# Output projection: residual blocks added through PSUM copies and accumulating DMAs, with retimed prefetch and look-ahead rates

A Trainium2 kernel in Tile, reviewed for correctness before it was run.

## The reference

~~~python
import math
import jax, jax.numpy as jnp
from jax import lax
import numpy as np
D_MODEL = 2048
BATCH = 1
SEQ = 512
DEPTH = 1
MIX_WIDTH = D_MODEL
ATTN_HEAD_DIM = 64
ATTN_WIDTH = MIX_WIDTH // 2
ATTN_HEADS = ATTN_WIDTH // ATTN_HEAD_DIM
DILATION_PATTERNS = ((128, 1), (512, 4), (2048, 16))
QBLK = 128
GLA_WIDTH = MIX_WIDTH - ATTN_WIDTH
GLA_HEADS = 4
GLA_KEY_WIDTH = GLA_WIDTH // 2
GLA_HEAD_DK = GLA_KEY_WIDTH // GLA_HEADS
GLA_HEAD_DV = GLA_WIDTH // GLA_HEADS
GLA_GATE_RANK = 16
GLA_GATE_TAU = 16.0
GLA_CHUNK = 64
FFN_HIDDEN = -(-(8 * D_MODEL) // (3 * 256)) * 256
REL_BUCKETS = 32
REL_MAX_DISTANCE = 1024
NORM_EPS = 1e-6
IN_SIZES = (ATTN_WIDTH, ATTN_WIDTH, ATTN_WIDTH,
            GLA_KEY_WIDTH, GLA_KEY_WIDTH, GLA_WIDTH, GLA_WIDTH, 2 * GLA_GATE_RANK)
IN_WIDTH = 3 * ATTN_WIDTH + 2 * GLA_KEY_WIDTH + 2 * GLA_WIDTH + 2 * GLA_GATE_RANK
kernel_name = "hybrid_dilated_attn_gla_encoder_layer"
def rmsnorm(x, w):
    x32 = x.astype(jnp.float32)
    y = x32 * lax.rsqrt(jnp.mean(x32 * x32, axis=-1, keepdims=True) + NORM_EPS)
    return y.astype(x.dtype) * w
def _t5_bucket(rel):
    nb = REL_BUCKETS // 2
    ret = np.where(rel > 0, nb, 0)
    n = np.abs(rel)
    max_exact = nb // 2
    large = max_exact + (np.log(np.maximum(n, 1) / max_exact)
                         / math.log(REL_MAX_DISTANCE / max_exact)
                         * (nb - max_exact)).astype(np.int64)
    large = np.minimum(large, nb - 1)
    return (ret + np.where(n < max_exact, n, large)).astype(np.int32)
def _band_layout(L, radius, dilation):
    nb = -(-L // QBLK)
    span = QBLK + 2 * radius
    key_idx = np.arange(nb)[:, None] * QBLK + np.arange(span)[None, :]
    kpos = key_idx - radius
    qpos = np.arange(nb)[:, None] * QBLK + np.arange(QBLK)[None, :]
    off = kpos[:, None, :] - qpos[:, :, None]
    valid = (np.abs(off) <= radius) & (kpos[:, None, :] >= 0) & (kpos[:, None, :] < L)
    bucket = _t5_bucket(off[0] * dilation)
    return nb, key_idx, valid, bucket
def _from_sub(t, L, S):
    B, H, r = t.shape[:3]
    rest = t.shape[5:]
    t = t.reshape((B, H, r, -1) + rest)[:, :, :, :L]
    t = jnp.swapaxes(t, 2, 3)
    return t.reshape((B, H, S) + rest)
def dilated_window_attention(q, k, v, rel_table, window, dilation):
    B, H, S, Dh = q.shape
    L = S // dilation
    R = (window // 2) // dilation
    nb, key_idx, valid, bucket = _band_layout(L, R, dilation)
    Lp = nb * QBLK
    def to_sub(t):
        return t.reshape(B, H, L, dilation, Dh).transpose(0, 1, 3, 2, 4)
    zpad = ((0, 0), (0, 0), (0, 0))
    qs = jnp.pad(to_sub(q), zpad + ((0, Lp - L), (0, 0)))
    ks = jnp.pad(to_sub(k), zpad + ((R, Lp - L + R), (0, 0)))
    vs = jnp.pad(to_sub(v), zpad + ((R, Lp - L + R), (0, 0)))
    qb = qs.reshape(B, H, dilation, nb, QBLK, Dh)
    kb = ks[:, :, :, key_idx]
    vb = vs[:, :, :, key_idx]
    bias = jnp.transpose(rel_table[bucket].astype(jnp.float32), (2, 0, 1))
    logits = (jnp.einsum('bhrnqd,bhrnkd->bhrnqk', qb, kb).astype(jnp.float32)
              * (Dh ** -0.5) + bias[None, :, None, None])
    logits = jnp.where(valid[None, None, None], logits, -1e30)
    m = jnp.max(logits, axis=-1, keepdims=True)
    p = jnp.exp(logits - m)
    s = jnp.sum(p, axis=-1, keepdims=True)
    o = jnp.einsum('bhrnqk,bhrnkd->bhrnqd', p, vb.astype(jnp.float32)) / s
    lse = (m + jnp.log(s))[..., 0]
    return _from_sub(o, L, S), _from_sub(lse, L, S)
def mixture_of_dilations(q, k, v, rel_table):
    outs, lses = [], []
    for window, dilation in DILATION_PATTERNS:
        o, l = dilated_window_attention(q, k, v, rel_table, window, dilation)
        outs.append(o)
        lses.append(l)
    w = jax.nn.softmax(jnp.stack(lses, axis=0), axis=0)
    out = sum(w[i][..., None] * outs[i] for i in range(len(outs)))
    return out
def gla_causal(q, k, v, log_a):
    B, H, S, Dk = q.shape
    Dv = v.shape[-1]
    n = S // GLA_CHUNK
    qc = q.astype(jnp.float32).reshape(B, H, n, GLA_CHUNK, Dk)
    kc = k.astype(jnp.float32).reshape(B, H, n, GLA_CHUNK, Dk)
    vc = v.astype(jnp.float32).reshape(B, H, n, GLA_CHUNK, Dv)
    G = jnp.cumsum(log_a.astype(jnp.float32).reshape(B, H, n, GLA_CHUNK, Dk), axis=-2)
    q_in = qc * jnp.exp(G)
    k_in = kc * jnp.exp(-G)
    tril = jnp.tril(jnp.ones((GLA_CHUNK, GLA_CHUNK), jnp.float32))
    A = jnp.einsum('bhncd,bhnjd->bhncj', q_in, k_in) * tril
    intra = jnp.einsum('bhncj,bhnjv->bhncv', A, vc)
    G_last = G[..., -1:, :]
    k_end = kc * jnp.exp(G_last - G)
    U = jnp.einsum('bhnjd,bhnjv->bhndv', k_end, vc)
    decay = jnp.exp(G_last[..., 0, :])
    def step(state, inp):
        dec, u = inp
        return state * dec[..., None] + u, state
    _, S_prev = lax.scan(step, jnp.zeros((B, H, Dk, Dv), jnp.float32),
                         (jnp.moveaxis(decay, 2, 0), jnp.moveaxis(U, 2, 0)))
    S_prev = jnp.moveaxis(S_prev, 0, 2)
    inter = jnp.einsum('bhncd,bhndv->bhncv', q_in, S_prev)
    return (intra + inter).reshape(B, H, S, Dv)
def _heads(t, n_heads):
    B, S, W = t.shape
    return t.reshape(B, S, n_heads, W // n_heads).transpose(0, 2, 1, 3)
def _merge_heads(t):
    B, H, S, Dh = t.shape
    return t.transpose(0, 2, 1, 3).reshape(B, S, H * Dh)
def setup_inputs(seed: int = 0) -> dict:
    key = jax.random.key(seed)
    ks = jax.random.split(key, 16)
    f32 = jnp.float32
    nrm = lambda k, shape, scale: jax.random.normal(k, shape, f32) * scale
    return {
        "x": nrm(ks[0], (BATCH, SEQ, D_MODEL), 1.0),
        "attn_norm_w": 1.0 + nrm(ks[1], (DEPTH, D_MODEL), 0.02),
        "w_in": nrm(ks[2], (DEPTH, D_MODEL, IN_WIDTH), D_MODEL ** -0.5),
        "rel_bias_table": nrm(ks[3], (REL_BUCKETS, ATTN_HEADS), 0.3),
        "gla_gate_w_fwd": nrm(ks[4], (DEPTH, GLA_GATE_RANK, GLA_KEY_WIDTH), GLA_GATE_RANK ** -0.5),
        "gla_gate_b_fwd": nrm(ks[5], (DEPTH, GLA_KEY_WIDTH), 0.1),
        "gla_gate_w_bwd": nrm(ks[6], (DEPTH, GLA_GATE_RANK, GLA_KEY_WIDTH), GLA_GATE_RANK ** -0.5),
        "gla_gate_b_bwd": nrm(ks[7], (DEPTH, GLA_KEY_WIDTH), 0.1),
        "gla_norm_w": 1.0 + nrm(ks[8], (DEPTH, GLA_WIDTH), 0.02),
        "w_out": nrm(ks[9], (DEPTH, MIX_WIDTH, D_MODEL), MIX_WIDTH ** -0.5),
        "ffn_norm_w": 1.0 + nrm(ks[10], (DEPTH, D_MODEL), 0.02),
        "w_gate": nrm(ks[11], (DEPTH, D_MODEL, FFN_HIDDEN), D_MODEL ** -0.5),
        "w_up": nrm(ks[12], (DEPTH, D_MODEL, FFN_HIDDEN), D_MODEL ** -0.5),
        "w_down": nrm(ks[13], (DEPTH, FFN_HIDDEN, D_MODEL), FFN_HIDDEN ** -0.5),
        "final_norm_w": 1.0 + nrm(ks[14], (D_MODEL,), 0.02),
    }
def reference(x, attn_norm_w, w_in, rel_bias_table, gla_gate_w_fwd, gla_gate_b_fwd,
              gla_gate_w_bwd, gla_gate_b_bwd, gla_norm_w, w_out, ffn_norm_w,
              w_gate, w_up, w_down, final_norm_w):
    split_idx = []
    acc = 0
    for size in IN_SIZES[:-1]:
        acc += size
        split_idx.append(acc)
    for l in range(DEPTH):
        h = rmsnorm(x, attn_norm_w[l])
        proj = h @ w_in[l]
        aq, ak, av, gq, gk, gv, gr, glr = jnp.split(proj, split_idx, axis=-1)
        attn = mixture_of_dilations(_heads(aq, ATTN_HEADS), _heads(ak, ATTN_HEADS),
                                    _heads(av, ATTN_HEADS), rel_bias_table)
        attn_out = _merge_heads(attn).astype(x.dtype)
        lr_f, lr_b = glr[..., :GLA_GATE_RANK], glr[..., GLA_GATE_RANK:]
        log_a_f = jax.nn.log_sigmoid((lr_f @ gla_gate_w_fwd[l] + gla_gate_b_fwd[l])
                                     .astype(jnp.float32)) / GLA_GATE_TAU
        log_a_b = jax.nn.log_sigmoid((lr_b @ gla_gate_w_bwd[l] + gla_gate_b_bwd[l])
                                     .astype(jnp.float32)) / GLA_GATE_TAU
        qh = _heads(gq, GLA_HEADS) * (GLA_HEAD_DK ** -0.5)
        kh = _heads(gk, GLA_HEADS)
        vh = _heads(gv, GLA_HEADS)
        fwd = gla_causal(qh, kh, vh, _heads(log_a_f, GLA_HEADS))
        flip = lambda t: jnp.flip(t, axis=2)
        bwd = flip(gla_causal(flip(qh), flip(kh), flip(vh), flip(_heads(log_a_b, GLA_HEADS))))
        o = fwd + bwd
        o = o * lax.rsqrt(jnp.mean(o * o, axis=-1, keepdims=True) + NORM_EPS)
        gla_out = (_merge_heads(o).astype(x.dtype) * gla_norm_w[l]) * jax.nn.silu(gr)
        mixed = jnp.concatenate([attn_out, gla_out], axis=-1) @ w_out[l]
        x = x + mixed
        h = rmsnorm(x, ffn_norm_w[l])
        x = x + (jax.nn.silu(h @ w_gate[l]) * (h @ w_up[l])) @ w_down[l]
    return rmsnorm(x, final_norm_w)
_drawn_inputs = setup_inputs
def setup_inputs(seed=0):
    import zlib
    import numpy as np
    out = dict(_drawn_inputs(seed))
    spreads = {}
    factors = {'attn_norm_w': 2.99,
     'gla_gate_b_fwd': 4.355,
     'gla_gate_b_bwd': 4.477,
     'gla_norm_w': 6.885,
     'ffn_norm_w': 4.142,
     'final_norm_w': 7.755,
     'rel_bias_table': 2.748}
    for name, (base, spread) in spreads.items():
        noise = np.random.default_rng([zlib.crc32(name.encode()), seed]).standard_normal(out[name].shape)
        drawn = base * np.exp(spread * noise) if base else spread * noise
        out[name] = __import__('jax').numpy.asarray(drawn.astype(out[name].dtype))
    for name, factor in factors.items():
        out[name] = (out[name] * factor).astype(out[name].dtype)
    return out
~~~

## The kernel before

This version passed the check below.

Parts that the change does not touch are left out, as marked.

~~~python
import math
from collections import deque
import numpy as np
import concourse.bass as bass
from concourse import mybir
F32 = mybir.dt.float32
F32R = mybir.dt.float32r
U32 = mybir.dt.uint32
AF = mybir.ActivationFunctionType
OP = mybir.AluOpType
PSUM = bass.MemoryType.PSUM
DRAM = bass.MemoryType.DRAM
P = 128
D = 2048
S = 512
KT = D // P
NH = 16
DH = 64
NG = 4
FF = 5632
EPS = 1e-6
TAU = 16.0
BIG = 1e30
LINE = 1024
BIASW = 896
KEEP_X, KEEP_F, MOST_4 = 5, 2, 18
C_AQ, C_AK, C_AV = 0, 1024, 2048
C_GQ, C_GK, C_GV, C_GR, C_LR = 3072, 3584, 4096, 5120, 6144
# ... lines 29 to 59 left out
class Slots:
    def __init__(self, pool, n, cols, prefix):
        self.pool, self.cols, self.prefix = pool, cols, prefix
        self.free = deque(range(n))
        self.count = 0
    def get(self, dt=F32, shape=None):
# ... lines 66 to 69 left out
        s.t = self.pool.tile(
# ... lines 71 to 86 left out
def layer(nc, tc, x, attn_norm_w, w_in, rel_table, gw_f, gb_f, gw_b, gb_b, gla_norm_w, w_out,
# ... lines 88 to 93 left out
    with tc.manual_schedule(), \
            tc.tile_pool(name="cst", bufs=1) as cst, \
            tc.tile_pool(name="s2", bufs=1, reuse_waits="tile") as p2, \
            tc.tile_pool(name="s4", bufs=1, reuse_waits="tile") as p4, \
            tc.tile_pool(name="dr", bufs=1, space=DRAM) as dr, \
            tc.tile_pool(name="ps", bufs=1, space=PSUM, reuse_waits="tile") as pp:
        s2 = Slots(p2, N2, 512, "a")
        s4 = Slots(p4, N4, 1024, "b")
        ps = Slots(pp, 8, 512, "ps")
        def hilo(keep=0):
            if len(s2.free) >= 2 + keep and (len(s2.free) >= 2 * len(s4.free) or not s4.free):
                return s2.get(F32R), s2.get(F32R)
            return s4.pair()
        def side_by_side(src, keep, copy=None):
            sub = lambda o, x_, y_: dve.tensor_tensor(o, x_, y_, op=OP.subtract)
            if len(s2.free) < 2 + keep:
                o = s4.get(F32R, [P, 2, 512])
# ... lines 111 to 119 left out
        idn = cst.tile([P, P], F32, name="idn")
        wrow1 = cst.tile([16, P], F32, name="wrow1")
        wrow2 = cst.tile([32, P], F32, name="wrow2")
        wcol = cst.tile([P, 48], F32, name="wcol")
        masks = cst.tile([P, 2, P], U32, name="masks")
        small = cst.tile([P, 96], F32, name="small")
        small2 = cst.tile([P, 24], F32, name="small2")
        warm = cst.tile([P, P], F32, name="warm")
        ss1 = cst.tile([P, 20], F32, name="ss1")
        tabx = cst.tile([33, NH], F32, name="tabx")
        W_ATT, W_FFN, W_GLA, B_F, B_B = 0, 16, 32, 40, 44
        def tables(name):
            if state["set"] != name:
                state["set"] = name
                act.preload_act_table_set(name)
        EXP_LN, SILU = "natural_log_exp_and_others", "silu_and_others"
        state = {"credit": 0.0, "set": None, "ahead": 0.0, "big": 0}
        class Stream:
            def __init__(self):
# ... lines 139 to 172 left out
            def split(self, upto):
                self.rests(len(self.halves))
                end = len(self.halves) if self.until is None else 2 * self.until
                while self.n_conv < min(upto, end):
                    h = self.halves[self.n_conv]
                    if self.n_dma <= h[0]:
                        self.load()
                    raw = self.pieces[h[0]][1]
                    r = raw.t[:, h[1] * 512:(h[1] + 1) * 512]
                    if self.big is not None and self.n_conv >= self.big and len(s4.free) > 3:
                        h[2], h[3] = s4.pair()
                    else:
# ... lines 185 to 187 left out
                    self.n_conv += 1
                    if not self.lag:
                        self.rests(self.n_conv)
        st = Stream()
        AHEAD = 3
        def piece512(w, col, kt):
# ... lines 194 to 196 left out
            for i, (wi, c) in enumerate(ws):
                src = wi[kt * P:(kt + 2) * P, c:c + n].rearrange("(k p) c -> p k c", p=P)
                segs.append((src, lambda t, i=i, n=n: t.rearrange("p (k c) -> p k c", k=2)[:, :, i * n:(i + 1) * n]))
            return segs
        def piece256(w, col, kt):
            src = w[kt * P:(kt + 4) * P, col:col + 256].rearrange("(k p) c -> p k c", p=P)
            return [(src, lambda t: t.rearrange("p (k c) -> p k c", k=4))]
        side = deque()
        urgent = deque()
# ... lines 206 to 211 left out
                    urgent.popleft()
        def run_side(n):
            credit = n
            run_urgent()
            while side and credit > 0:
                try:
                    next(side[0])
                    credit -= 1
                except StopIteration:
                    side.popleft()
        def drain():
            while urgent or side:
                run_side(1)
        jobs = []
        class Job:
            fine = False
            lead = staticmethod(lambda i: AHEAD)
            drop = None
            between = None
            tail = None
            banks = None
            ahead = 0.0
        def job(kind, pieces, kts, acts, evac, rate=0.0, before=None, start=None, limit=None):
            j = Job()
            j.kind, j.kts, j.acts, j.evac, j.rate, j.before, j.start, j.limit = \
                kind, kts, acts, evac, rate, before, start, limit
            j.first = len(st.halves)
            st.add(pieces)
            j.n = len(st.halves) - j.first
            jobs.append(j)
            return j
        def run_job(j):
            if j.start:
                j.start()
            if j.limit:
                st.limit = j.limit
            banks = j.banks or [ps.get() for _ in range(4)]
            per = len(j.kts) // j.n
            for i in range(j.n):
                if j.before and j.tail is None:
                    j.before(i)
                st.load()
                st.split(j.first + i + (min(AHEAD, i + 1) if j.between and i else 1 if j.between else j.lead(i)) +
                         (0 if j.tail is None else max(0, 4 * (4 * j.tail + i - 3) // 3)))
                if j.tail is not None:
                    j.before(i)
                st.lag = j.fine
                st.rests(j.first + i + 1)
                _, _, wh, wl = st.halves[j.first + i]
                ks = j.kts[i * per:(i + 1) * per]
                for b in range(4):
                    if j.between:
                        j.between(i, b)
                    for s_, k in enumerate(ks):
# ... lines 266 to 271 left out
                            mm(o, wh.t[:, c], xh.t, start=first, stop=False)
                            mm(o, wh.t[:, c], xl.t, start=False, stop=False)
                            mm(o, wl.t[:, c], xh.t, start=False, stop=last)
                        else:
                            n = 512 // per
                            o = banks[b].t[:, 0:n]
                            c = slice(b * P, (b + 1) * P)
                            w = slice(s_ * n, (s_ + 1) * n)
                            on = bool(j.banks)
                            mm(o, xh.t[:, c], wh.t[:, w], start=first and not on, stop=False, skip_group_check=on)
                            mm(o, xh.t[:, c], wl.t[:, w], start=False, stop=False, skip_group_check=on)
                            mm(o, xl.t[:, c], wh.t[:, w], start=False, stop=last, skip_group_check=on)
                    if j.fine and b < 3:
                        state["credit"] += j.rate / 4
                        if state["credit"] >= 1:
                            state["credit"] -= 1
                            run_side(1)
                put(wh, wl)
                if j.drop:
                    for k in ks:
                        j.drop(k)
                state["ahead"] += j.ahead
                while state["ahead"] >= 1:
                    state["ahead"] -= 1
                    next(state["sums"], None)
                if i < j.n - 1:
                    state["credit"] += j.rate / 4 if j.fine else j.rate
                    n = int(state["credit"])
                    state["credit"] -= n
                    run_side(n)
            j.evac(banks)
        def rstd_of(*a):
            for _ in rstd_parts(*a):
                pass
        def rstd_parts(ss, n, r, scale, t):
            m, q = t
            dve.tensor_scalar(m, ss, scale, EPS, op0=OP.mult, op1=OP.add)
            yield
            tables(EXP_LN)
            act.activation(q, m, AF.Ln)
            act.activation(r, q, AF.Exp, scale=-0.5)
            yield
            dve.tensor_tensor(q, r, r, op=OP.mult)
# ... lines 315 to 317 left out
        def rows_of(rstd):
            b = ps.get()
            for t in range(4):
                mm(b.t[:, t * P:(t + 1) * P], rstd[:, t:t + 1].to_broadcast([P, P]), idn,
                   start=True, stop=True)
            s = s2.get()
            act.copy(s.t, b.t)
            put(b)
            return s
        def weighted(tiles, k, wc, f):
            b = ps.get()
            for t in range(4):
                pe.transpose(b.t[:, t * P:(t + 1) * P], tiles[t].t[:, (k % 4) * P:(k % 4 + 1) * P], idn)
# ... lines 331 to 358 left out
        def prep(k):
            w = wcol[:, W_ATT + k:W_ATT + k + 1]
            q, odd = divmod(k, 2)
            b = ps.get()
            for t in range(4):
                pe.transpose(b.t[:, t * P:(t + 1) * P], x_block(k, t), idn)
            hi, lo = hT[k] = s4.pair()
            if not odd:
                fB[q] = s4.get(F32, [P, 2, 512])
            f = fB[q].t[:, odd]
# ... lines 369 to 386 left out
        def block_sums(f, t13, t24):
            a, z = slice(0, 256), slice(256, 512)
            sub = lambda o, x_, y_: dve.tensor_tensor(o, x_, y_, op=OP.subtract)
            sub(t13[:, a], f[:, 0, a], f[:, 0, z])
            sub(t13[:, z], f[:, 1, z], f[:, 0, z])
# ... lines 392 to 425 left out
        line = dr.tile([NH, LINE], F32, name="line")
        biast = {}
        QK = {}
        VS = {}
# ... lines 430 to 451 left out
        qkd = dr.tile([8, P, 1024], F32, name="qkd")
        vd = dr.tile([8, P, 1024], F32, name="vd")
# ... lines 454 to 505 left out
        AT, PT, OT = {}, {}, {}
# ... lines 507 to 509 left out
        UNITS = 4 * NH
# ... lines 511 to 531 left out
        def att_exp(u):
            L = AT[u]
# ... lines 534 to 653 left out
        G = {}
# ... lines 655 to 705 left out
        gqd = dr.tile([4, P, 512], F32, name="gqd")
        gfd = dr.tile([2, P, 1024], F32, name="gfd")
        gvd = dr.tile([4, P, 1024], F32, name="gvd")
# ... lines 709 to 729 left out
        def evac_gv(pr):
            def f(banks):
                for t in range(4):
# ... lines 733 to 739 left out
                    if t % 2:
                        pool.dma_start(out=gvd[2 * pr + t // 2], in_=v.t.rearrange("p b c -> p (b c)"))
                        put(v)
                if pr == 0:
# ... lines 744 to 746 left out
        grd = dr.tile([4, P, 1024], F32, name="grd")
# ... lines 748 to 781 left out
        def gla(h):
            r3 = lambda s: s.t.rearrange("p (b c) -> p b c", c=P)
            fb = (slice(None), slice(None, None, -1))
            cols = small2 if h % 2 else small[:, 68:92]
# ... lines 786 to 788 left out
            for d in range(2):
                z = ps.get()
                mm(z.t, G["gw"][d].t[:, h * P:(h + 1) * P], G["lr"].t, start=True, stop=True)
                zs.append(z)
            if h == NG - 1:
# ... lines 794 to 796 left out
            for d in range(2):
# ... lines 798 to 802 left out
                act.activation(l.t, l.t, AF.Ln, bias=1.0)
                dve.tensor_scalar(m.t, zs[d].t, bcol, 0.0, op0=OP.add, op1=OP.min)
                put(zs[d])
                las.append((m, l))
# ... lines 807 to 851 left out
            yield
            centre(1)
            yield
            times(0)
            exps(1)
            yield
            times(1)
            if h % 2 == 0:
                load_gv(h // 2)
            yield
            yield
            for _ in range(2 if h == 0 else 0):
                yield
            put(gq.pop(h), gk.pop(h))
            if h == NG - 1:
                put(*G["res"])
            T, kt = [], []
            for d in range(2):
                T.append(s2.get())
                pool.memset(T[d].t, 0.0)
            for d in range(2):
                a, tr = ps.get(), ps.get()
                for b in range(4):
                    c = slice(b * P, (b + 1) * P)
                    pe.transpose(tr.t[:, c], ks[d].t[:, c], idn)
                for b in range(4):
                    c = slice(b * P, (b + 1) * P)
                    mm(a.t[:, c], ks[d].t[:, c], qs[d].t[:, c], start=True, stop=True)
                put(ks[d])
                yield
                dve.copy_predicated(r3(T[d]), masks[:, d:d + 1, :].to_broadcast([P, 4, P]),
                                    a.t.rearrange("p (b c) -> p b c", c=P))
                put(a)
                kk = s2.get()
                act.copy(kk.t, tr.t)
                put(tr)
                kt.append(kk)
            yield
            dve.tensor_tensor(T[0].t, T[0].t, T[1].t, op=OP.add)
            put(T[1])
            v = [gv[h // 2][b // 2].t[:, b % 2, (h % 2) * 256:(h % 2 + 1) * 256] for b in range(4)]
            S_ = [{}, {}]
            orders = ((0, 1, 2), (3, 2, 1))
            uss, stts = [], []
            def sums(d):
                us = [ps.get() for _ in range(2)]
                for n, b in enumerate(orders[d]):
                    mm(us[n // 2].t[:, (n % 2) * 256:(n % 2 + 1) * 256], kt[d].t[:, b * P:(b + 1) * P], v[b],
                       start=True, stop=True)
                put(kt[d])
                uss.append(us)
# ... lines 903 to 925 left out
            chain(1)
            os_ = [ps.get() for _ in range(2)]
            def states(d):
                for b in range(4):
                    if b in S_[d]:
                        mm(os_[b // 2].t[:, b % 2 * 256:(b % 2 + 1) * 256], qs[d].t[:, b * P:(b + 1) * P], S_[d][b],
                           start=False, stop=d == (b < 3), skip_group_check=True)
            for b in range(4):
                mm(os_[b // 2].t[:, b % 2 * 256:(b % 2 + 1) * 256], T[0].t[:, b * P:(b + 1) * P], v[b],
                   start=b % 2 == 0, stop=False, skip_group_check=True)
            states(0)
            yield
# ... lines 938 to 949 left out
            yield
            for part in rstd_parts(ss, 4, rs, 1.0 / 256, (cols[:, 16:20], cols[:, 20:24])):
                yield
            for i in range(2):
# ... lines 954 to 959 left out
            for i in range(2):
                tr = ps.get()
                for b in range(4):
                    pe.transpose(tr.t[:, b * P:(b + 1) * P],
                                 on.t[:, b, i * P:(i + 1) * P], idn)
                o = s2.get()
                dve.scalar_tensor_tensor(o.t, tr.t, wcol[:, W_GLA + 2 * h + i:W_GLA + 2 * h + i + 1],
                                         gate[h][1 - i].t if h < 2 else gate[h][1 - i].t[:, 1 - i],
                                         op0=OP.mult, op1=OP.mult)
                put(tr)
                gout[2 * h + i] = o
            g = gate.pop(h)
# ... lines 972 to 975 left out
        def spin(n):
            b = ps.get()
            for _ in range(n):
                mm(b.t[:, 0:P], warm, warm, start=True, stop=True)
            put(b)
        def start0():
# ... lines 982 to 1005 left out
            bias_loads(sp)
            b = ps.get(F32, [P, 16])
            pe.transpose(b.t, wrow1, idn[0:16, 0:16])
            dve.tensor_copy(wcol[:, 0:16], b.t)
# ... lines 1010 to 1023 left out
        def before0(i):
# ... lines 1025 to 1028 left out
            if i == 10:
                b = ps.get(F32, [P, 32])
                pe.transpose(b.t, wrow2, idn[0:32, 0:32])
                dve.tensor_copy(wcol[:, 16:48], b.t)
# ... lines 1033 to 1039 left out
            if i in (5, 7, 10, 14):
                put(*xt.pop((5, 7, 10, 14).index(i)))
        def job_av(half, **kw):
            return job("B", [piece512(w_in, C_AV + half * 512, k) for k in range(0, KT, 2)], list(range(KT)), acts_h,
                       evac_av(half), rate=1.0, **kw)
        def before_front(i):
            if i >= 9:
# ... lines 1047 to 1049 left out
            if i == 14:
                fr.split(0)
        job_av(0, before=before0, start=start0, limit=3).between = between0
        st.big = len(st.halves)
        job_av(1, before=before_front)
        st.until = len(st.pieces)
        def gstart():
            side.append(slow(low_rank()))
            side.append(attention())
        def before_first(i):
            if i == 1:
                urgent.appendleft(load_qk(0))
            if i == 4:
                load_v(0)
            if i == 7:
                fr.late()
        n_front = len(jobs)
        RATES = (3.1, 4.0)
        APART = 12
        seg = [(w_in, C_GQ + 256), (w_in, C_GK + 256)]
        job("A", [piece512(seg, None, k) for k in range(0, KT, 2)], list(range(KT)), acts_h,
            evac_gqk, rate=RATES[0], start=gstart, before=before_first, limit=3)
        for pr in range(2):
            j = job("B", [piece512(w_in, C_GV + pr * 512, k) for k in range(0, KT, 2)], list(range(KT)), acts_h,
                    evac_gv(pr), rate=RATES[0],
                    before=(lambda i: load_gates() if i == 12 else None) if pr else None)
        j.drop = lambda k: put(*hT.pop(k))
        x1 = {}
        xd = dr.tile([16, P, 512], F32, name="xd")
        gd = dr.tile([FF // 256, P, 1024], F32, name="gd")
        def load_res(c):
            x1[c] = []
            for _ in range(2):
                o = s4.get(F32, [P, 2, 512])
                for i in range(2):
                    v = Slot()
                    v.t, v.f, v.i, v.home = o.t[:, i], o.t[:, i], o.i, None if i else s4
                    x1[c].append(v)
            for t in range(4):
                pool.dma_start(out=x1[c][t].t, in_=x[t * P:(t + 1) * P, c * 512:(c + 1) * 512])
        NP = KT // 2
        xs = {}
        def half_split(src, n=512):
            if n == 512:
                if state["big"] < MOST_4:
                    state["big"] += 1
                    hi, lo = s4.pair()
                else:
                    hi, lo = s2.get(F32R), s2.get(F32R)
                return (hi, lo), hi.t, lo.t, hi.f
            o = s2.get(F32R, [P, 2, 256])
            return (o,), o.t[:, 0], o.t[:, 1], o.f[:, 0]
        def pair_operands(q, f):
            t_ = s4.get(F32, [P, 2, 512])
            t13, t24 = t_.t[:, 0], t_.t[:, 1]
            block_sums(f.t, t13, t24)
            yield
            x_ = {}
            o = s2.get(F32R, [P, 2, 256])
            act.copy(o.t[:, 0], f.t[:, 0, 0:256])
            dve.tensor_tensor(o.t[:, 1], f.t[:, 0, 0:256], o.f[:, 0], op=OP.subtract)
            x_["B11"] = o.t
            slots = [o]
            more, (x_["B21"], x_["B22"]) = side_by_side(f.t[:, 1], 99)
            slots += more
            put(f)
            yield
            more, (x_["T2"], x_["T4"]) = side_by_side(t24, 99 if q < 4 else KEEP_F)
            slots += more
            yield
            more, (x_["T1"], x_["T3"]) = side_by_side(t13, 99 if q < 4 else KEEP_F)
            slots += more
            put(t_)
            yield
            xs[q] = dict(x_, slots=slots)
        def evac_out(c, part=False):
            def f(banks):
                for t in range(4):
                    dve.tensor_tensor(x1[c][t].t, x1[c][t].t, banks[t].t, op=OP.add)
                    put(banks[t])
                if not part:
                    urgent.append(rest())
            def rest():
                yield
                for t in range(4):
                    squares(c, t, x1[c], ss2)
                    pool.dma_start(out=xd[4 * c + t], in_=x1[c][t].t)
                if c == 3:
                    dve.tensor_reduce(sum2, ss2.rearrange("p (t c) -> p t c", c=4), op=OP.add,
                                      axis=mybir.AxisListType.X)
                    rstd_of(sum2, 4, rstd2, 1.0 / D, scr)
                fs_ = {}
                for q in (2 * c, 2 * c + 1):
                    fs_[q] = s4.get(F32, [P, 2, 512])
                    for k in range(2):
                        weighted(x1[c], 2 * q + k, W_FFN, fs_[q].t[:, k])
                    yield
                put(*x1.pop(c))
                if c == 3:
                    rb[2] = rows_of(rstd2)
                for q in (2 * c, 2 * c + 1):
                    yield from pair_operands(q, fs_.pop(q))
            return f
        def before_out(c):
            def f(i):
                run_urgent()
                if c == 1 and i in (0, 2):
                    ff.sums(ff.n_sums, halves=True)
                if c >= 2:
                    i += 8 * (c - 2)
                    if i >= 6:
                        ff.most = 3 if i < 9 else 5
                        ff.load()
                    if i in (9, 11, 14):
                        ff.sums(ff.n_sums, halves=True)
                    if i in (13, 15):
                        ff.split((i - 13) // 2)
            return f
        def start_out(c):
            def f():
                if c == 1:
                    put(rb.pop(1))
                if c != 1:
                    load_res(c)
            return f
        def drop_mix(k):
            put(*mixh.pop(k))
        def job_out(c, a, z, evac, **kw):
            return job("B", [piece512(w_out, c * 512, k) for k in range(a, z, 2)], list(range(a, z)),
                       lambda k: mixh[k], evac, limit=3, **kw)
        def load_first(i):
            if i == 12:
                ff.most = 2
                ff.load()
        for c in (1, 2, 3):
            job_out(c, 0, 8, evac_out(c, True), rate=RATES[1], start=start_out(c),
                    before=(lambda i: load_res(1) if i == 3 else None) if c == 1 else None)
        n_in = len(jobs)
        jobs[n_front + 2].lead = lambda i: AHEAD + (i > 11) + (i > 13)
        j = job_out(0, 0, KT, evac_out(0), rate=RATES[1], start=start_out(0), before=load_first)
        for j in jobs[n_front:]:
            j.fine = True
        j.drop = lambda k: drop_mix(k) if k < 8 else None
        for j in jobs[n_front + 3:]:
            j.lead = lambda i: AHEAD + 4
        for c in (1, 2, 3):
            j = job_out(c, 8, KT, evac_out(c), rate=1.0, before=before_out(c))
        j.drop = drop_mix
        n_out = len(jobs) - 1
        class Blocks:
            def begin(self, seq, a, n):
                self.seq, self.n = seq, len(seq)
                self.shape = lambda k: [P, a, k, n]
                self.raw, self.S, self.sets = {}, {}, {}
                self.n_load = self.n_sums = 0
                self.most = 3
            def load(self):
                while self.n_load < self.n and len(self.raw) < self.most and s4.free:
                    r = self.raw[self.n_load] = s4.get(F32, self.shape(4))
                    self.read(self.n_load, r)
                    self.n_load += 1
            def read(self, i, r):
                w, k, n_kt, col, n = self.source(*self.seq[i])
                sp.dma_start(out=r.t.rearrange("p a b c -> p (a b c)").rearrange("p (k c) -> p k c", k=n_kt),
                             in_=w[k * P:(k + n_kt) * P, col:col + n].rearrange("(k p) c -> p k c", p=P))
            def sums(self, i, halves=False):
                if i != self.n_sums or i >= self.n:
                    return
                self.n_sums += 1
                if i not in self.raw:
                    self.load()
                r = self.raw[i].t
# ... lines 1222 to 1231 left out
            def split(self, i):
                if i >= self.n or i in self.sets:
                    return
                r, S = self.raw[i], self.S[i]
                cut = lambda t: [t] if len(S) == 1 else [t[:, p:p + 1] for p in range(2)]
                hs = [s4.get(F32R, self.shape(n)) for n in (3, 4)]
                parts = [[r.t[:, :, 1:4]], [x_.t for x_ in S]]
# ... lines 1239 to 1250 left out
        class Feed(Blocks):
            PRODUCTS = (("R", 0, "B11"), ("Z", 2, "T2"), ("Z", 1, "T1"), ("Z", 0, "T3"), ("R", 2, "B21"),
                        ("R", 1, "T4"), ("Z", 3, "B22"))
            NARROW = ((0, 0), (1, 0), (2, 0), (2, 1), (0, 1), (3, 1), (3, 0))
            def __init__(self):
# ... lines 1256 to 1263 left out
                self.sd = dr.tile([len(self.pre), P, 1024], F32, name="sd")
            def source(self, u, q):
                w, j = self.units[u]
                return w, 4 * q, 4, j * 256, 256
            def ahead(self):
                todo, held = deque(self.pre), deque()
                def load():
# ... lines 1271 to 1276 left out
                while todo or held:
                    load()
                    if not held:
                        yield
                        continue
                    i, r = held.popleft()
                    b = lambda n: r.t[:, :, n]
                    for o, x_ in ((1, 0), (0, 2), (2, 1), (3, 2)):
                        dve.tensor_tensor(b(o), b(o), b(x_), op=OP.add)
                        yield
                    pool.dma_start(out=self.sd[self.pre[i]], in_=r.t.rearrange("p a b c -> p (a b c)"))
                    put(r)
            def sums(self, i, halves=False):
                if i in self.pre and i == self.n_sums:
                    self.n_sums += 1
                    S = s4.get(F32, self.shape(4))
# ... lines 1293 to 1296 left out
            def products(self, i, banks):
# ... lines 1298 to 1302 left out
                wide = u >= self.wide
                together = wide and not first and not last
                rest = []
                def narrow():
                    for o, wl, xh, end in rest:
                        mm(o, wl, xh, start=False, stop=end, skip_group_check=True)
                    rest.clear()
                for n, (kind, b, x) in enumerate(self.PRODUCTS):
                    for p in range(2):
# ... lines 1312 to 1316 left out
                        if wide:
                            if n == len(banks):
                                banks.append(ps.get())
                            o = banks[n].t
                            mm(o.rearrange("p (s t) -> p s t", s=2), wh, x_, start=first and p == 0, stop=False,
                               skip_group_check=True)
                            rest.append((o[:, 0:256], wl, xh, end))
                        else:
                            bank, half = self.NARROW[n]
                            o = banks[bank].t[:, half * 256:(half + 1) * 256]
                            head = first and bank not in open_
                            open_.add(bank)
                            mm(o, wh, xh, start=head, stop=False, skip_group_check=True)
                            mm(o, wh, xl, start=False, stop=False, skip_group_check=True)
                            mm(o, wl, xh, start=False, stop=end, skip_group_check=True)
# ... lines 1332 to 1370 left out
            def evac(self, u, banks):
# ... lines 1372 to 1376 left out
                A, B, C, E = (b.t for b in banks)
# ... lines 1378 to 1556 left out
        md = dr.tile([28, P, 512], F32, name="md")
        class Down(Blocks):
# ... lines 1559 to 1623 left out
            def products(self, i):
                ch, c, q = self.seq[i]
                (rh, rl), (sh, sl) = st_ = self.sets.pop(i)
                R = lambda n: (rh.t[:, 0, n], rl.t[:, 0, n])
                Z = lambda n: (sh.t[:, 0, n], sl.t[:, 0, n])
# ... lines 1629 to 1754 left out
        def before_later(c):
            def f(i):
# ... lines 1757 to 1762 left out
                if i == 1:
                    x1[c] = [s2.get() for _ in range(4)]
                    for t in range(4):
                        sp.dma_start(out=x1[c][t].t, in_=xd[4 * c + t])
                if i == 2 and c < 3:
                    for t in range(4):
                        dn.seed(c + 1, t)
            return f
        LAST = 40
        state["g"] = 0
        in_pieces = len(st.pieces)
        down_first = len(st.halves)
        for c in range(4):
            j = job("B", [piece512(w_down, c * 512, k) for k in (0, 2)], list(range(4)),
                    lambda k: gT[k], evac_down(c), before=before_down(c))
            if c == 3:
                j.drop = drop_g
        down_pieces = len(st.pieces)
        n_down = len(jobs)
        later_first = len(st.halves)
        later_jobs = []
        for c in range(4):
            j = job("B", [piece512(w_down, c * 512, k) for k in (LAST - 4, LAST - 2)], list(range(LAST - 4, LAST)),
                    lambda k: gT[k], evac_later(c), before=before_later(c))
            later_jobs.append(j)
            j.tail = c
# ... lines 1789 to 1793 left out
        def load_wf():
            pool.memset(ss1[:, 4:5], EPS * D)
            for c in range(4):
                t = s2.get()
                src = final_norm_w[c * 512:(c + 1) * 512].rearrange("(o c) -> o c", o=1)
                pool.dma_start(out=t.t, in_=src.to_broadcast([P, 512]))
                wf.append(t)
        def finish():
# ... lines 1802 to 1805 left out
            def later(t, ys):
# ... lines 1807 to 1809 left out
                for c in range(4):
                    o = ys[c]
                    dve.scalar_tensor_tensor(o.t, x1[c][t].t, rstdf[:, t:t + 1], wf[c].t, op0=OP.mult, op1=OP.mult)
                    sp.dma_start(out=out[t * P:(t + 1) * P, c * 512:(c + 1) * 512], in_=o.t)
            def products(b, t, c, cols):
# ... lines 1815 to 1822 left out
            def last(ys):
# ... lines 1824 to 1826 left out
                junk = s2.get()
                x_ = x1[c][t].t
                for h in range(2):
                    cols = slice(h * 256, (h + 1) * 256)
                    b = ps.get()
                    products(b, t, c, cols)
                    dve.scalar_tensor_tensor(x_[:, cols], b.t[:, cols], rstd2[:, t:t + 1], x_[:, cols],
# ... lines 1834 to 1853 left out
            def run():
                for t in range(4):
                    ys = []
                    for c in range(4):
                        y = s2.get()
                        ys.append(y)
                        if t == 3 and c == 3:
                            last(ys)
                            break
                        b = ps.get()
                        products(b, t, c, slice(0, 512))
                        residual(c, t, b)
                        squares(c, t, x1[c], ss2 if t < 3 else ss1[:, 0:4], 0 if t == 3 else 4 * t)
                        if t == 3:
                            dve.tensor_tensor(y.t, x1[c][t].t, wf[c].t, op=OP.mult)
                    else:
                        later(t, ys)
                    put(*ys, *(x1[c][t] for c in range(4)))
            return run
        run_last = finish()
        state["sums"] = ff.ahead()
        for n, j in enumerate(jobs):
            j.ahead = {n_out: 0.0, n_out - 1: 1.0}.get(n, (2.25 if n == n_in else 2.0) if n_in <= n < n_out else {0: 0.5, 1: 1.25, 2: 1.5}[n - n_in + 3] if n_in - 3 <= n < n_in else 0.0)
        for n, j in enumerate(jobs):
            if n == n_down:
                dn.run()
                tables(EXP_LN)
            if n == n_down + 3:
                load_wf()
            run_job(j)
            if n == n_front - 1:
                assert not side
                fr.run()
                st.big = None
            if n == n_out:
                assert next(state["sums"], 0) == 0
                ff.run()
        drain()
        run_last()
_INS = ["x", "attn_norm_w", "w_in", "rel_bias_table", "gla_gate_w_fwd", "gla_gate_b_fwd", "gla_gate_w_bwd",
        "gla_gate_b_bwd", "gla_norm_w", "w_out", "ffn_norm_w", "w_gate", "w_up", "w_down", "final_norm_w"]
_OUTS = [((1, 512, 2048), "float32")]
def kernel(**inputs):
    import concourse.bacc as _bacc
# ... lines 1898 to 1902 left out
    for name, a in [(n, inputs[n]) for n in _INS] + list(consts.items()):
        a = np.ascontiguousarray(a)
        arrays[f"in_{name}_dram"] = a
        args.append(nc.dram_tensor(f"in_{name}_dram", a.shape, mybir.dt.from_np(a.dtype), kind="ExternalInput").ap())
    for i, (shape, dtype) in enumerate(_OUTS):
        args.append(nc.dram_tensor(f"out_{i}_dram", shape, mybir.dt.from_np(np.dtype(dtype)), kind="ExternalOutput").ap())
# ... lines 1909 to 1914 left out
~~~

## The change

The first-half output-projection jobs leave partial sums in PSUM that must be joined with the residual `x`. The change moves part of that addition off VectorE: for the tiles listed in `BY_ACT`, ScalarE copies the bank into the residual tile and a GpSimd DMA with `accum_op=OP.add` adds `x` on arrival. The remaining tiles keep the preload of `x` and the VectorE add. Weight look-ahead, the rate of the feed-forward pre-sums (now a function of the step) and the order of two PSUM banks in the GLA part are retuned to match.

~~~diff
--- before.py
+++ after.py
@@ -229,9 +229,9 @@
             drop = None
             between = None
             tail = None
             banks = None
-            ahead = 0.0
+            ahead = staticmethod(lambda i: 0.0)
         def job(kind, pieces, kts, acts, evac, rate=0.0, before=None, start=None, limit=None):
             j = Job()
             j.kind, j.kts, j.acts, j.evac, j.rate, j.before, j.start, j.limit = \
                 kind, kts, acts, evac, rate, before, start, limit
@@ -289,9 +289,9 @@
                 put(wh, wl)
                 if j.drop:
                     for k in ks:
                         j.drop(k)
-                state["ahead"] += j.ahead
+                state["ahead"] += j.ahead(i)
                 while state["ahead"] >= 1:
                     state["ahead"] -= 1
                     next(state["sums"], None)
                 if i < j.n - 1:
@@ -869,9 +869,9 @@
             for d in range(2):
                 T.append(s2.get())
                 pool.memset(T[d].t, 0.0)
             for d in range(2):
-                a, tr = ps.get(), ps.get()
+                tr, a = ps.get(), ps.get()
                 for b in range(4):
                     c = slice(b * P, (b + 1) * P)
                     pe.transpose(tr.t[:, c], ks[d].t[:, c], idn)
                 for b in range(4):
@@ -1076,18 +1076,19 @@
         j.drop = lambda k: put(*hT.pop(k))
         x1 = {}
         xd = dr.tile([16, P, 512], F32, name="xd")
         gd = dr.tile([FF // 256, P, 1024], F32, name="gd")
-        def load_res(c):
+        BY_ACT = {0: (), 1: (0, 1, 2, 3), 2: (1, 3), 3: (1, 3)}
+        def res_tiles(c):
             x1[c] = []
             for _ in range(2):
                 o = s4.get(F32, [P, 2, 512])
                 for i in range(2):
                     v = Slot()
                     v.t, v.f, v.i, v.home = o.t[:, i], o.t[:, i], o.i, None if i else s4
                     x1[c].append(v)
-            for t in range(4):
-                pool.dma_start(out=x1[c][t].t, in_=x[t * P:(t + 1) * P, c * 512:(c + 1) * 512])
+        def load_res(c, t, **kw):
+            pool.dma_start(out=x1[c][t].t, in_=x[t * P:(t + 1) * P, c * 512:(c + 1) * 512], **kw)
         NP = KT // 2
         xs = {}
         def half_split(src, n=512):
             if n == 512:
@@ -1123,10 +1124,16 @@
             yield
             xs[q] = dict(x_, slots=slots)
         def evac_out(c, part=False):
             def f(banks):
+                if c not in x1:
+                    res_tiles(c)
                 for t in range(4):
-                    dve.tensor_tensor(x1[c][t].t, x1[c][t].t, banks[t].t, op=OP.add)
+                    if part and t in BY_ACT[c]:
+                        act.copy(x1[c][t].t, banks[t].t)
+                        load_res(c, t, accum_op=OP.add)
+                    else:
+                        dve.tensor_tensor(x1[c][t].t, x1[c][t].t, banks[t].t, op=OP.add)
                     put(banks[t])
                 if not part:
                     urgent.append(rest())
             def rest():
@@ -1168,10 +1175,14 @@
         def start_out(c):
             def f():
                 if c == 1:
                     put(rb.pop(1))
-                if c != 1:
-                    load_res(c)
+                else:
+                    return
+                res_tiles(c)
+                for t in range(4):
+                    if t not in BY_ACT[c]:
+                        load_res(c, t)
             return f
         def drop_mix(k):
             put(*mixh.pop(k))
         def job_out(c, a, z, evac, **kw):
@@ -1181,18 +1192,18 @@
             if i == 12:
                 ff.most = 2
                 ff.load()
         for c in (1, 2, 3):
-            job_out(c, 0, 8, evac_out(c, True), rate=RATES[1], start=start_out(c),
-                    before=(lambda i: load_res(1) if i == 3 else None) if c == 1 else None)
+            job_out(c, 0, 8, evac_out(c, True), rate=RATES[1], start=start_out(c))
         n_in = len(jobs)
-        jobs[n_front + 2].lead = lambda i: AHEAD + (i > 11) + (i > 13)
+        jobs[n_front + 2].lead = lambda i: AHEAD + (i > 10) + (i > 12) + (i > 14)
         j = job_out(0, 0, KT, evac_out(0), rate=RATES[1], start=start_out(0), before=load_first)
         for j in jobs[n_front:]:
             j.fine = True
         j.drop = lambda k: drop_mix(k) if k < 8 else None
         for j in jobs[n_front + 3:]:
             j.lead = lambda i: AHEAD + 4
+        jobs[n_front + 3].lead = lambda i: AHEAD + min(4, 3 + i)
         for c in (1, 2, 3):
             j = job_out(c, 8, KT, evac_out(c), rate=1.0, before=before_out(c))
         j.drop = drop_mix
         n_out = len(jobs) - 1
@@ -1872,9 +1883,10 @@
             return run
         run_last = finish()
         state["sums"] = ff.ahead()
         for n, j in enumerate(jobs):
-            j.ahead = {n_out: 0.0, n_out - 1: 1.0}.get(n, (2.25 if n == n_in else 2.0) if n_in <= n < n_out else {0: 0.5, 1: 1.25, 2: 1.5}[n - n_in + 3] if n_in - 3 <= n < n_in else 0.0)
+            a = {n_out: 0.0, n_out - 1: 1.0}.get(n, 2.0 if n_in <= n < n_out else {0: 0.5, 1: 1.25, 2: 1.5}[n - n_in + 3] if n_in - 3 <= n < n_in else 0.0)
+            j.ahead = (lambda i: 1.5 if i < 6 else 2.75) if n == n_in else lambda i, a=a: a
         for n, j in enumerate(jobs):
             if n == n_down:
                 dn.run()
                 tables(EXP_LN)
~~~

## The check

The check is the build for the chip, then a run in the instruction-level simulator with its race detector on. The run must end, and the outputs must be finite and agree with the reference within bounds. The ways it can end:

A. it passes
B. a data race: two accesses to the same memory (SBUF, PSUM or DRAM) that nothing orders, a PSUM bank conflict among them
C. a semaphore race: a wait that different increments can meet, or an increment or clear that is not ordered with a wait and can change what the wait sees
D. deadlock or hang: instructions wait on each other for ever, whether the build finds the cycle, the simulator stops, or the run times out
E. NaN or inf turns up in an output or on the way
F. wrong values: finite, but they differ from the reference by more than the check allows
G. a read of memory that was never written or still holds another tile's data, or an access out of bounds
H. the build refuses the kernel: no space, an operand or instruction that the hardware rules do not allow, or a check of the builder such as low-precision accumulation
I. the chip stops the program with an error

## The review, before the run

**Who fills `x1[c][t]`.** There are sixteen residual blocks, c = 0..3 by t = 0..3. Each must receive `x` exactly once. The old `load_res(c)` issued all four loads of a column, at the job's start for c = 0, 2, 3 and at step 3 for c = 1. Now there are two call sites: `load_res(c, t)` in `start_out`, for tiles not in `BY_ACT[c]`, and `load_res(c, t, accum_op=OP.add)` in `evac_out`, for tiles in it.

Tracing `start_out(c)`:
- c = 1 runs `put(rb.pop(1))`, falls through to `res_tiles(1)`, and loops over t. `BY_ACT[1]` holds all four tiles, so it issues no load.
- c = 2, 3 and 0 take `else: return`. No tile is allocated and nothing is loaded.

So the plain preload never runs for any column. The only column that reaches the loop is the one with nothing to load.

Tracing `evac_out`:
- c = 1, part: all four tiles take `act.copy` and then the accumulating DMA. This is correct.
- c = 2, part: `if c not in x1: res_tiles(c)` makes two fresh s4 tiles. For t = 0, `t in BY_ACT[2]` is false, so the code runs `dve.tensor_tensor(x1[c][t].t, x1[c][t].t, banks[t].t, op=OP.add)`. Its first input is a half of a tile that no instruction has written. The same holds for t = 2.
- c = 3, part: t = 0 and 2 likewise.
- c = 0, not part: all four tiles likewise.

Eight loads are issued where sixteen are needed. Eight blocks are read with no earlier write. The `if c not in x1` guard supplies the allocation, so there is no KeyError to expose the missing load. The s4 slots are recycled throughout the kernel, so the bytes almost certainly belong to an earlier tile. The simulator refuses such a read, and never-written bytes would be NaN. Even without that refusal, `x` would be missing from eight blocks.

The first such read in program order is the VectorE add for c = 2, t = 0, at the end of the second partial job.

**The new accumulate path.** The DMA is issued from `pool`, and the Trainium skill's page on DMA ties accumulate-during-DMA to the GpSimd path. Source and destination are both F32. `act.copy` writes the tile before the DMA, and the second-half `evac_out` reads it afterwards. Tile tracks these accesses, so they are ordered. `put(banks[t])` follows the traced copy, which is safe.

**Slots.** c = 1 now takes its two s4 tiles at the job's start instead of step 3, while columns 2, 3 and 0 take theirs at evacuation. Old steady state was seven converted halves plus two residual slots. New: the preceding job's last lead is 6, leaving five halves at entry, then `AHEAD + min(4, 3 + i)` gives 6 and then 7. That is similar pressure, but `ff.ahead()` and `ff.load()` also draw on s4, and part of that code is not shown. Exhaustion during the build is the main rival outcome.

**Look-ahead.** `j.ahead(i)` is set for every job, and `a=a` binds the value in the loop. The n_in job totals 6·1.5 + 10·2.75 = 36.5 against 36 before, so the exhaustion assert at `n_out` should still hold.

**PSUM order.** `tr, a = ps.get(), ps.get()` only swaps which bank each gets. Writers, readers and puts are unchanged.

**Numerics.** The order of the two-term fp32 add does not matter.

**Least trusted place:** the `else: return` in `start_out`, together with the VectorE branch of `evac_out`.

Chances: A 2%, B 2%, C 1%, D 2%, E 5%, F 4%, G 75%, H 8%, I 1%.

Forecast: G

## The result

The version read memory that it had not written, or went out of bounds.

~~~text
RuntimeError: Attempt to read data for sbuf tensor b0_631_7066 (id: 1067) accessed memory that's potentially conflicting with
  - b0_606_6642 (line 70, 
~~~

## The repair

A later version passed the same check. Against the failing version:

~~~diff
--- before.py
+++ after.py
@@ -1071,27 +1071,25 @@
             evac_gqk, rate=RATES[0], start=gstart, before=before_first, limit=3)
         for pr in range(2):
             j = job("B", [piece512(w_in, C_GV + pr * 512, k) for k in range(0, KT, 2)], list(range(KT)), acts_h,
                     evac_gv(pr), rate=RATES[0],
                     before=(lambda i: load_gates() if i == 12 else None) if pr else None)
         j.drop = lambda k: put(*hT.pop(k))
         x1 = {}
         xd = dr.tile([16, P, 512], F32, name="xd")
         gd = dr.tile([FF // 256, P, 1024], F32, name="gd")
-        BY_ACT = {0: (), 1: (0, 1, 2, 3), 2: (1, 3), 3: (1, 3)}
-        def res_tiles(c):
-            x1[c] = []
-            for _ in range(2):
-                o = s4.get(F32, [P, 2, 512])
-                for i in range(2):
-                    v = Slot()
-                    v.t, v.f, v.i, v.home = o.t[:, i], o.t[:, i], o.i, None if i else s4
-                    x1[c].append(v)
+        BY_ACT = {0: (), 1: (0, 1), 2: (1,), 3: (1,)}
+        def res_tile(c, n):
+            x1.setdefault(c, [None] * 4)
+            o = s4.get(F32, [P, 2, 512])
+            for i in range(2):
+                v = x1[c][2 * n + i] = Slot()
+                v.t, v.f, v.i, v.home = o.t[:, i], o.t[:, i], o.i, None if i else s4
         def load_res(c, t, **kw):
             pool.dma_start(out=x1[c][t].t, in_=x[t * P:(t + 1) * P, c * 512:(c + 1) * 512], **kw)
         NP = KT // 2
         xs = {}
         def half_split(src, n=512):
             if n == 512:
                 if state["big"] < MOST_4:
                     state["big"] += 1
                     hi, lo = s4.pair()
@@ -1119,22 +1117,22 @@
             slots += more
             yield
             more, (x_["T1"], x_["T3"]) = side_by_side(t13, 99 if q < 4 else KEEP_F)
             slots += more
             put(t_)
             yield
             xs[q] = dict(x_, slots=slots)
         def evac_out(c, part=False):
             def f(banks):
-                if c not in x1:
-                    res_tiles(c)
                 for t in range(4):
-                    if part and t in BY_ACT[c]:
+                    if part and t // 2 in BY_ACT[c]:
+                        if t % 2 == 0:
+                            res_tile(c, t // 2)
                         act.copy(x1[c][t].t, banks[t].t)
                         load_res(c, t, accum_op=OP.add)
                     else:
                         dve.tensor_tensor(x1[c][t].t, x1[c][t].t, banks[t].t, op=OP.add)
                     put(banks[t])
                 if not part:
                     urgent.append(rest())
             def rest():
                 yield
@@ -1170,23 +1168,22 @@
                     if i in (9, 11, 14):
                         ff.sums(ff.n_sums, halves=True)
                     if i in (13, 15):
                         ff.split((i - 13) // 2)
             return f
         def start_out(c):
             def f():
                 if c == 1:
                     put(rb.pop(1))
-                else:
-                    return
-                res_tiles(c)
                 for t in range(4):
-                    if t not in BY_ACT[c]:
+                    if t // 2 not in BY_ACT[c]:
+                        if t % 2 == 0:
+                            res_tile(c, t // 2)
                         load_res(c, t)
             return f
         def drop_mix(k):
             put(*mixh.pop(k))
         def job_out(c, a, z, evac, **kw):
             return job("B", [piece512(w_out, c * 512, k) for k in range(a, z, 2)], list(range(a, z)),
                        lambda k: mixh[k], evac, limit=3, **kw)
         def load_first(i):
             if i == 12:
~~~

## Why

**The fault.** Each residual block `x1[c][t]` must receive `x` once, either by a plain `load_res(c, t)` before the VectorE add or by an accumulating `load_res(c, t, accum_op=OP.add)` after a ScalarE copy. The plain loads sit in `start_out`, behind a branch that lets only column 1 through:

`if c == 1: put(rb.pop(1))` / `else: return`

Columns 2, 3 and 0 return before `res_tiles(c)` and the load loop. Column 1 reaches the loop, but `BY_ACT[1]` is `(0, 1, 2, 3)`, so `if t not in BY_ACT[c]` is false for every t. The plain load is therefore never issued.

In `evac_out`, `if c not in x1: res_tiles(c)` then allocates the missing column, so the Python code goes on without a KeyError. For column 2, t = 0 is not in `BY_ACT[2] = (1, 3)`, so this runs:

`dve.tensor_tensor(x1[c][t].t, x1[c][t].t, banks[t].t, op=OP.add)`

Its first input and its output are the same half of a fresh tile. The add is the first write of that half and reads it in the same instruction, so the read has no earlier write. The same holds for column 2, t = 2, column 3, t = 0 and 2, and all four blocks of column 0. Accumulating loads cover 4 + 2 + 2 = 8 blocks, and the other 8 of 16 never get `x`.

**The message.** Line 70 of the kernel is `s.t = self.pool.tile(` in `Slots.get`. The name begins with `b0`, and `"b"` is the prefix of `s4`, the pool that `res_tiles` draws from. `b0_631_7066` was read while the bytes were still held against `b0_606_6642`, presumably an earlier tile of the same slot. That is a read of a recycled slot before the new tile wrote the bytes.

**The repair.** The cure is in `start_out`. `else: return` is gone, and every t with `t // 2 not in BY_ACT[c]` now gets `res_tile` and `load_res(c, t)`. Columns 2 and 3 preload t = 0 and 1, and column 0 preloads all four. `evac_out` loses the `if c not in x1` fallback and allocates only for tiles that `act.copy` is about to write. Plain loads are 2 + 2 + 4 = 8 and accumulating loads 4 + 2 + 2 = 8, so all 16 blocks get `x`. This is a real cure: it restores missing data and does not merely quiet the check.

The new meaning of `BY_ACT`, indices of double tiles in place of t, goes with a change of when slots are taken: a copied tile takes its slot only at evacuation. The fault does not call for it. Keeping `BY_ACT` by t and moving the `return` under `c == 1` should also give every block its load (not run).

**Not involved.** The swapped `tr, a`, the `lead` functions, the per-step `ahead` and the accumulating DMA on `pool` all stay in the version that passed.

**Not settled.** The message is cut and names no instruction. In code order the first bad read is column 2, t = 0, but that `b0_631_7066` is that column's tile is inferred. The lines that form tile names are left out.

## On a chip

Yes, by the code: no instruction loads `x` for eight of the sixteen blocks, so the adds would join the partial sums to whatever the recycled slot held, and the output would be wrong. The ownership check belongs to the simulator, and no page shows the chip making one; the chip was not run.

## The review in hindsight

The review was right in both cause and letter. What decided it was tracing `start_out(c)` for each of the four columns with `BY_ACT` in hand, which gave "the plain preload never runs for any column." It then followed each t through `evac_out` and counted eight loads where sixteen are needed.

It also saw why nothing failed earlier: the `if c not in x1` guard supplies the allocation, so the missing load raises no KeyError. The review took the `s4` slots to be recycled, and the message names two `b0` tiles, which agrees. The repair keeps the accumulating DMA, the bank swap and the per-step `ahead` rates, which the review cleared; it also keeps the `lead` changes, whose slot pressure the review left open.

## What to carry to other kernels

When a change splits one fill into two paths, list every (column, tile) pair and count that each gets its data exactly once and that its bytes are written before the first read of them; an accumulating DMA reads its destination too. Trace an early `return` with every value of its condition, since an inverted branch can send through only the case that has nothing to do. Look hard at a guard that allocates a buffer when it is missing: it supplies space but no contents. An in-place add on a fresh tile is a read before any write.
